# A change to a kernel

A Trainium2 kernel in raw Bass. Each change is traced through the code before it is run; then its result is given, and at the end why.

## The inputs

From the reference program:

~~~python
D_MODEL = 1024
BATCH = 1
SEQ = 512
DEPTH = 2
N_BRANCHES = 4
BRANCH_WIDTH = D_MODEL // 4
HEAD_DIM = 64
N_HEADS = BRANCH_WIDTH // HEAD_DIM
HGRN_CHUNK = 64
IDX_HEADS = 8
IDX_DIM = 32
TOPK_MAX = 256
Q_BLOCK = 128
ROPE_THETA = 10000.0
RWKV_W_LORA = 32
RWKV_A_LORA = 32
RWKV_V_LORA = 32
RWKV_G_LORA = 64
RWKV_COLS = 3 * BRANCH_WIDTH + RWKV_W_LORA + RWKV_A_LORA + RWKV_G_LORA
D_FF = 4 * D_MODEL
NORM_EPS = 1e-6
RWKV_GN_EPS = 64e-5
MASK_VALUE = -1e30
COL_SIZES = (
    BRANCH_WIDTH, BRANCH_WIDTH, BRANCH_WIDTH, BRANCH_WIDTH,
    BRANCH_WIDTH, BRANCH_WIDTH, BRANCH_WIDTH,
    IDX_HEADS * IDX_DIM, IDX_DIM, IDX_HEADS,
    RWKV_COLS,
    BRANCH_WIDTH, BRANCH_WIDTH, BRANCH_WIDTH, N_HEADS,
    N_BRANCHES * D_MODEL,
)
IN_COLS = sum(COL_SIZES)
kernel_name = 'hybrid_gated_hgrn2_dsa_rwkv7_fox'
F32 = jnp.float32
_drawn_inputs = setup_inputs
def setup_inputs(seed: int = 0) -> dict:
    key = jax.random.key(seed)
    ks = jax.random.split(key, 32)
    W = BRANCH_WIDTH
    def nrm(k, shape, scale):
        return scale * jax.random.normal(k, shape, F32)
    def gain(k, n):
        return 1.0 + nrm(k, (DEPTH, n), 0.02)
    return {
        'x': nrm(ks[0], (BATCH, SEQ, D_MODEL), 1.0),
        'norm_mix_pre': gain(ks[1], D_MODEL),
        'norm_mix_post': gain(ks[2], D_MODEL),
        'norm_mlp_pre': gain(ks[3], D_MODEL),
        'norm_mlp_post': gain(ks[4], D_MODEL),
        'w_in': nrm(ks[5], (DEPTH, D_MODEL, IN_COLS), D_MODEL ** -0.5),
        'w_branch': nrm(ks[6], (DEPTH, N_BRANCHES, W, D_MODEL), W ** -0.5),
        'w_out': nrm(ks[7], (DEPTH, D_MODEL, D_MODEL), D_MODEL ** -0.5),
        'hgrn_lb_logits': nrm(ks[8], (DEPTH, W), 1.0),
        'hgrn_norm_w': gain(ks[9], HEAD_DIM),
        'fox_f_bias': 2.0 + nrm(ks[10], (DEPTH, N_HEADS), 0.5),
        'rwkv_mu': jax.random.uniform(ks[11], (DEPTH, RWKV_COLS), F32),
        'rwkv_w0': -3.0 + nrm(ks[12], (DEPTH, W), 1.0),
        'rwkv_w2': nrm(ks[13], (DEPTH, RWKV_W_LORA, W), 0.5 * RWKV_W_LORA ** -0.5),
        'rwkv_a0': nrm(ks[14], (DEPTH, W), 0.5),
        'rwkv_a2': nrm(ks[15], (DEPTH, RWKV_A_LORA, W), RWKV_A_LORA ** -0.5),
        'rwkv_g2': nrm(ks[16], (DEPTH, RWKV_G_LORA, W), RWKV_G_LORA ** -0.5),
        'rwkv_k_k': 0.85 + nrm(ks[17], (DEPTH, W), 0.05),
        'rwkv_k_a': 1.0 + nrm(ks[18], (DEPTH, W), 0.05),
        'rwkv_r_k': nrm(ks[19], (DEPTH, N_HEADS, HEAD_DIM), 0.1),
        'rwkv_ln_w': gain(ks[20], W),
        'rwkv_ln_b': nrm(ks[21], (DEPTH, W), 0.02),
        'rwkv_v0': nrm(ks[22], (DEPTH - 1, W), 0.5),
        'rwkv_v1': nrm(ks[23], (DEPTH - 1, W, RWKV_V_LORA), W ** -0.5),
        'rwkv_v2': nrm(ks[24], (DEPTH - 1, RWKV_V_LORA, W), RWKV_V_LORA ** -0.5),
        'w_up': nrm(ks[25], (DEPTH, D_MODEL, D_FF), D_MODEL ** -0.5),
        'w_down': nrm(ks[26], (DEPTH, D_FF, D_MODEL), D_FF ** -0.5),
    }
def setup_inputs(seed=0):
    import zlib
    import numpy as np
    out = dict(_drawn_inputs(seed))
    spreads = {}
    factors = {'norm_mlp_pre': 2.72,
     'norm_mlp_post': 2.907,
     'hgrn_norm_w': 13.517,
     'rwkv_ln_w': 19.107,
     'rwkv_ln_b': 18.539,
     'norm_mix_post': 2.749,
     'fox_f_bias': 5.521,
     'rwkv_r_k': 4.058}
    for name, (base, spread) in spreads.items():
        noise = np.random.default_rng([zlib.crc32(name.encode()), seed]).standard_normal(out[name].shape)
        drawn = base * np.exp(spread * noise) if base else spread * noise
        out[name] = jnp.asarray(drawn.astype(out[name].dtype))
    for name, factor in factors.items():
        out[name] = (out[name] * factor).astype(out[name].dtype)
    return out
~~~

## The kernel

This version passes the check below. Parts that the changes do not touch are left out, as marked.

~~~python
import numpy as np
import concourse.bass as bass
from concourse import mybir
from contextlib import ExitStack
LAYERS, T, D = 2, 512, 1024
P = 128
KT = D // P
W = D // 4
HD = 64
H = W // HD
NT = T // P
FT = W // P
# ... lines 13 to 68 left out
SLOT = [slot_of(c) for c in range(CHUNKS)]
# ... lines 70 to 83 left out
def schedule():
    reach, taken, gated = {}, {}, {}
    at = 0
    def place(key, steps, limit):
        nonlocal at
        at = max(at, min(at + steps, END[INDEX[limit]]))
        reach[key], taken[key], gated[key] = at, at - TAKE_LAG, at - GATE_LAG
# ... lines 91 to 93 left out
        at = max(at, end)
# ... lines 95 to 97 left out
    for lv in range(8):
# ... lines 99 to 114 left out
    for i in range(16):
        for n in range(2):
            place(("b_att", i, n), FILL["b_att"][n][i % 2], ("gate1", 3))
            taken[("b_att", i, n)] = held
    all_of("C", ("gate1", 3))
# ... lines 120 to 134 stand in the diff
    for i in range(4):
        place(("d_prep", i), FILL["d_prep"][i], ("gate3", 3))
    taken[("d_prep", 3)] = at
    held = at
    for i in range(16):
        for n in range(2):
            place(("d_att", i, n), FILL["d_att"][n], ("gate3", 3))
            taken[("d_att", i, n)] = held
    all_of("branches", ("branch3", KT - 1))
    all_of("rest", ("out", KT - 1))
# ... lines 145 to 151 stand in the diff
for name, n in (("pre", 8), ("post", 8), ("mpre", 8), ("mpost", 8), ("hgw", 1), ("lb0", 2), ("lb1", 2),
                ("foxb", 1), ("mu", 7), ("w0", 2), ("a0", 2), ("kk", 2), ("ka", 2), ("rk", 2), ("lnw", 2),
# ... lines 154 to 165 left out
LEVELS = [2 ** i for i in range(7)]
NM = len(LEVELS) * P + (len(LEVELS) - 1) * HD
def constants():
# ... lines 169 to 174 left out
    def rot(dim):
        half, r = dim // 2, j % dim
# ... lines 177 to 191 left out
    m, low = np.zeros((P, len(LEVELS), P), np.float32), np.zeros((P, len(LEVELS) - 1, HD), np.float32)
    for k, n in enumerate(LEVELS):
        same = i // (2 * n) == j // (2 * n)
        m[:, k] = same & (i % (2 * n) < n) & (j % (2 * n) >= n)
        if 2 * n <= HD:
            low[:, k] = np.tile(m[0:HD, k, 0:HD].T, (2, 1))
# ... lines 198 to 208 left out
    def at(self, layer, k):
        return self.handle, layer * self.per_layer + k
    def up(self, times=1):
        self.count += times
        return self.handle, 1
def trunk_kernel(nc, x_in, wproj, wmerge, wrest, par_in, con_in, mask_in, rope_in, out):
# ... lines 215 to 217 left out
    MUL, ADD, SUB = ALU.mult, ALU.add, ALU.subtract
    ctx = ExitStack()
    with ctx:
        def sb(name, shape, dt=f32):
            return ctx.enter_context(nc.sbuf_tensor(name, shape, dt))
# ... lines 223 to 230 left out
        def signal(name, per_layer):
            signals.append(Signal(ctx.enter_context(nc.semaphore(name)), name, per_layer))
            return signals[-1]
# ... lines 234 to 248 left out
        slab = sb("slab", [P, 20, FT * T])
# ... lines 250 to 255 left out
        y_f = nc.alloc_sbuf_tensor_at("y_f32", [P, 4, FT * T], f32, offset=y0)
# ... lines 257 to 268 left out
        rstd = sb("rstd", [P, T])
        small = sb("small", [P, T])
        iw = sb("iw", [P, NT, IH])
        st = sb("st", [P, FT, HD])
        lb = sb("lb", [P, 2, FT])
        col = sb("col", [P, 8, 8])
# ... lines 275 to 277 left out
        ps = [ctx.enter_context(nc.psum_tensor(f"bank{i}", [P, 512], f32)) for i in range(8)]
        def S(i, half=None):
            v = slab[:, i, :].rearrange("p (t n) -> p t n", t=FT)
            return v if half is None else v[:, half, :]
        def C(name, lo=0, hi=P, n=P):
            return con[lo:hi, CC[name]:CC[name] + n]
# ... lines 284 to 287 left out
        def heads(ap):
            return ap.rearrange("p (h t) -> p h t", t=P)
        def over_heads(ap):
            return ap[:, None, :].to_broadcast([P, H, P])
        def over_pair(ap):
            return ap[:, None, :].to_broadcast([P, 2 * H, P])
        def halves(ap, n, half):
            return ap.rearrange("p (b two n) -> p b two n", two=2, n=n)[:, :, half, :]
        def packed(ap, n):
            return ap.rearrange("p (b n) -> p b n", n=n)
        def level_half(k, n):
            v = halves(msk[:, k * P:(k + 1) * P], n, 1)
            return v[:, None, :, :].to_broadcast([P, H, P // (2 * n), n])
        def level(k):
            return over_heads(msk[:, k * P:(k + 1) * P])
        def lower_level(k):
            m = len(LEVELS) * P + k * HD
            return msk[:, m:m + HD]
        def eyes(n):
# ... lines 307 to 316 stand in the diff
        v2w = par[0:32, NPAR + 320:NPAR + 576]
        once = ctx.enter_context(nc.semaphore("tables_loaded"))
# ... lines 319 to 327 left out
        carrier = ctx.enter_context(nc.semaphore("wait_carrier"))
# ... lines 329 to 336 left out
        act_took = signal("act_took_dense", ACT0)
        dve_took = signal("dve_took_dense", DVE0 + 16 * QUARTERS)
        relu_done = signal("relu_ready", 8 * QUARTERS)
        hid_hi = signal("hidden_hi_ready", 8 * QUARTERS)
        dve_step = signal("dve_step", 182)
        act_step = signal("act_step", 9)
        in_sq = signal("entry_squared", 2 * KT)
        entry_added = signal("entry_squares_added", 1)
        o_sq = signal("out_squared", KT + 4)
# ... lines 346 to 426 left out
        c_til = signal("c_operands_ready", 1)
# ... lines 428 to 440 stand in the diff
        c_uu = signal("c_solution_taken", NT)
        c_y = signal("c_outputs_ready", NT)
        c_yu = signal("c_outputs_taken", NT)
        c_s = signal("c_state_update_ready", NT)
        c_st = signal("c_state_ready", NT + 1)
        c_sum = signal("c_state_summed", NT)
# ... lines 447 to 531 left out
        def _(pe):
# ... lines 533 to 535 left out
            for L in layers():
# ... lines 537 to 807 left out
                for t in range(FT):
                    pe.wait_ge(*c_sq.at(L, t + 1))
                    mm(ps[4 + t][:, :], C("blk"), S(5, t), start=True, stop=True).then_inc(*c_ss.up())
                dense(("c_prep", 0))
                for t in range(FT):
# ... lines 813 to 815 left out
                    mm(ps[6 + t][:, :], C("blk"), S(0, t), start=True, stop=True).then_inc(*c_ss.up())
# ... lines 817 to 819 left out
                for src in (8, 5, 14):
                    for half in range(2):
                        if n_tr >= 4:
                            pe.wait_ge(*(c_trv if n_tr % 2 else c_tru).at(L, 1))
# ... lines 824 to 829 left out
                pe.wait_ge(*c_tru.at(L, 2))
                pe.wait_ge(*c_trv.at(L, 2))
                RT, AA, KK, BB = S(6), S(7), S(8), S(5)
                tm = [slab[:, i, :].rearrange("p (c n) -> p c n", c=NT) for i in (1, 2, 4)]
                MTm, RBm, RKm, X_, XT_, R_ = c_halves
                def pairwise(c, a_, b_, banks, col0, last=True):
                    cs = slice(c * P, (c + 1) * P)
                    for t in range(FT):
                        for side in range(2):
                            lo = side * HD
                            ins = mm(banks[side][:, col0 + t * P:col0 + (t + 1) * P],
# ... lines 841 to 987 stand in the diff
                dense(("c_norm", 0))
                for t in range(FT):
                    pe.wait_ge(*c_csq.at(L, t + 1))
                    if t == 0:
                        pe.wait_ge(*c_st.at(L, NT + 1))
                    mm(ps[6 + t][:, :], C("blk"), S(5, t), start=True, stop=True).then_inc(*c_var.up())
                dense(("c_norm", 1))
# ... lines 995 to 1100 left out
        def _(act):
            fn = act.activation
            def link(ins, sig=act_step):
                ins.then_inc(*sig.up())
                act.wait_ge(*sig.at(L, sig.count))
# ... lines 1106 to 1134 left out
            for L in layers():
# ... lines 1136 to 1170 left out
                def take(place_):
                    take_steps(TAKEN_TO[place_], REACH[place_] - TAKE_LAG)
# ... lines 1173 to 1351 left out
                if L:
                    act.wait_ge(*c_vh.at(0, 1))
                    fn(S(11, 0)[0:32, :], ps[5][0:32, :], ACT.Copy).then_inc(*c_vhc.up())
# ... lines 1355 to 1375 left out
                fn(col[:, 3, :], col[:, 4, :], ACT.Exp, scale=-fade).then_inc(*c_exd.up())
                if L == 0:
                    fn(v1st[:, :, :].rearrange("p t n -> p (t n)"), slab[:, 14, :], ACT.Copy)
                take("c_start")
                take(("c_prep", 0))
                tmf = [slab[:, i, :] for i in (1, 2, 4)]
                for n_tr in (0, 2, 4):
                    act.wait_ge(*c_tr.at(L, n_tr + 1))
# ... lines 1384 to 1413 stand in the diff
                    fn(rhs_[:, :, 1, :], ps[4][:, 0:P].rearrange("p (t v) -> p t v", v=HD), ACT.Copy).then_inc(*c_bu.up())
                    take(("c_out", c, 0))
                    act.wait_ge(*c_u.at(L, c + 1))
                    fn(R_[:, 256:512], ps[5][:, 0:256], ACT.Copy).then_inc(*c_uu.up())
                    take(("c_out", c, 1))
# ... lines 1419 to 1425 stand in the diff
                    fn(S(5, t), S(3, t), ACT.Square).then_inc(*c_csq.up())
                take(("c_norm", 1))
# ... lines 1428 to 1431 left out
                take("D")
# ... lines 1433 to 1436 left out
                fn(s5, s5, ACT.Ln, bias=C("ones", SM_F, SM_F + H, 1)).then_inc(*d_ln.up())
                take(("d_prep", 0))
                for h in range(H):
                    act.wait_ge(*d_bc.at(L, h + 1))
                    fn(S(14 + h // 2, h % 2), ps[4 + h][:, :], ACT.Copy).then_inc(*d_bcu.up())
# ... lines 1442 to 1446 left out
                def out_taken(m, n=None):
# ... lines 1448 to 1454 left out
                    fn(tmp[:, m % 4, cols] if m else rstd[:, :], b_, ACT.Square).then_inc(*o_sq.up())
                    if n != 0:
                        fn(mix[:, m, cols], b_, ACT.Copy).then_inc(*act_took.up())
# ... lines 1458 to 1461 left out
                for m in range(4, KT):
                    act.wait_ge(*merged.at(L, 2 * KT + m + 1))
                    fn(u[0][:, m, :], acc[:, m, :], ACT.Copy).then_inc(*m_hi.up())
# ... lines 1465 to 1606 left out
        def _(dve):
            tt, ts, stt = dve.tensor_tensor, dve.tensor_scalar, dve.scalar_tensor_tensor
            def link(ins, sig=dve_step):
                ins.then_inc(*sig.up())
                dve.wait_ge(*sig.at(L, sig.count))
# ... lines 1612 to 1631 left out
            dve.tensor_copy(ident_r, C("ident"))
# ... lines 1633 to 1637 left out
            for L in layers():
                def carry_wait():
                    dve.sem_inc(carrier, 1)
# ... lines 1641 to 1674 left out
                def gated(place_):
                    gated_to(GATED_TO[place_])
# ... lines 1677 to 1897 left out
                def top_k(masked, probs):
                    top = {1: col[:, 0, :], 2: col[:, 3, :], 3: col[:, 4, :]}
# ... lines 1900 to 1929 left out
                for t in range(FT):
                    carry_wait()
# ... lines 1932 to 1970 left out
                link(dve.memset(st[:, :, :], 0.0), c_st)
                gated(("c_prep", 1))
                X_, XT_ = c_halves[3:5]
                for n_tr in (1, 3, 5):
# ... lines 1975 to 1983 stand in the diff
                    pair = pairs.rearrange("p (m t two n) -> p m t two n", m=2, two=2, n=P)
                    mask = C(name)[:, None, None, :].to_broadcast([P, 2, FT, P])
                    tt(pair[:, :, :, side, :], bank_[:, :].rearrange("p (m t n) -> p m t n", m=2, n=P), mask, MUL).then_inc(*c_mu.up())
# ... lines 1987 to 2050 stand in the diff
                link(ins, c_cen)
                dve.wait_ge(*c_var.at(L, 2))
                for t in range(FT):
                    ins = ts(S(5, t), ps[6 + t][:, :], 1.0 / HD, GN_EPS, MUL, ADD)
# ... lines 2055 to 2075 left out
                carry_wait()
# ... lines 2077 to 2232 left out
~~~

## The check

Each version is built for the chip and then run in the instruction-level simulator with its race detector on. The run must end, and the outputs must be finite and agree with the reference within bounds. A version can fail by a data race, a semaphore race, a deadlock, NaN or inf, wrong values, a read of memory that it has not written, or a refusal by the build. The simulator fills memory that was never written with NaN and refuses most reads of bytes that still belong to an earlier tile. The race detector takes semaphore waits and drains, with what follows from them, as order. Queue order serves between TensorE's matmuls and transposes, except in the row-tile case below; on another engine it does not order a compute instruction's write after an earlier compute instruction's read, whatever the distance. It also counts as data races, when nothing orders them, two engines on one PSUM bank and 32-partition quadrant, reads included; two matmuls from different row tiles of one tiling mode into one bank and quadrant; and two Pool instructions in which different Q7 cores both read or both write the same 16 partitions, the cores being counted from each operand's start partition. A wait on an engine's compute instruction covers its earlier compute instructions. Most reads of SBUF or PSUM bytes last written under another tensor's name are refused, padding included.

## Change 1, to the kernel above

~~~diff
--- before.py
+++ after.py
@@ -120,15 +120,14 @@
     place("c_start", FILL["c_start"], ("gate2", 2))
     for i in range(2):
         place(("c_prep", i), FILL["c_prep"][i], ("gate2", 2))
-    for g in range(NT // 2):
+    for n in range(2):
+        place(("c_mask", n), FILL["c_mask"][n], ("gate2", 2))
+    for lv in range(1, 7):
         for n in range(2):
-            place(("c_mask", g, n), FILL["c_mask"][n], ("gate2", 2))
-        for lv in range(1, 7):
-            for n in range(2):
-                place(("c_level", g, lv, n), FILL["c_level"][n], ("gate2", 2))
-        for c in (2 * g, 2 * g + 1):
-            for i in range(4 - c % 2):
-                place(("c_out", c, i), FILL["c_out"][c % 2][i], ("gate2", 2))
+            place(("c_level", lv, n), FILL["c_level"][n], ("gate2", 2))
+    for c in range(NT):
+        for i in range(4 - (c == NT - 1)):
+            place(("c_out", c, i), FILL["c_out"][i], ("gate2", 2))
     for i in range(2):
         place(("c_norm", i), FILL["c_norm"], ("dv", 1))
     all_of("D", ("gate2", 3))
@@ -145,7 +144,7 @@
     return reach, taken, gated
 TAKE_LAG, GATE_LAG = 4, 2
 FILL = {"a_level": (8, 8, 8, 8, 8, 8, 8, 8), "a_keys": 2, "a_chunk": 2, "a_norm": 4, "b_rope": (8, 4, 4, 3, 3, 3, 3), "b_ix": 1, "b_topk": (5, 6),
-        "b_att": ((1, 1), (1, 0)), "c_start": 4, "c_prep": (16, 13), "c_mask": (2, 3), "c_level": (2, 2), "c_out": ((1, 1, 2, 2), (1, 1, 0)), "c_norm": 4,
+        "b_att": ((1, 1), (1, 0)), "c_start": 4, "c_prep": (16, 13), "c_mask": (2, 3), "c_level": (2, 2), "c_out": (2, 2, 3, 3), "c_norm": 4,
         "d_prep": (20, 10, 5, 5), "d_att": (1, 1)}
 REACH, TAKEN_TO, GATED_TO = schedule()
 PC, _n = {}, 0
@@ -307,10 +306,10 @@
             return C("eye2", n=HD)[:, None, :].to_broadcast([P, n, HD])
         def half(i):
             return slab[:, i // 2, (i % 2) * T:(i % 2 + 1) * T]
-        c_lt = [half(24), rstd[:, :]]
-        c_halves = [half(25), half(26), half(27), half(28), y_f[:, 0, :], half(31)]
-        c_turned = half(29)
-        c_pps = [slab[:, 9, 0:T], y_f[:, 2, 0:T]]
+        c_lt = [half(24), rstd[:, :], half(6), half(7)]
+        c_halves = [half(25), half(26), half(27), slab[:, 14, :], [y_f[:, 0, :], slab[:, 9, :]], half(31)]
+        c_turned = slab[:, 10, :]
+        c_pps = [slab[:, 11, :], y_f[:, 2, :]]
         c_pairs = [slab[:, 12, :], slab[:, 13, :]]
         lora = par[:, NPAR:NPAR + 256]
         v1w = par[:, NPAR + 256:NPAR + 320].rearrange("p (t n) -> p t n", t=FT)
@@ -428,13 +427,13 @@
         c_tr = signal("c_transposed", 6)
         c_tru = signal("c_transposes_taken_even", 3)
         c_trv = signal("c_transposes_taken_odd", 3)
-        c_m = signal("c_pairwise_ready", 6 * NT)
-        c_mu = signal("c_pairwise_masked", 7 * NT)
-        c_x1 = signal("c_inverse_started", NT // 2)
-        c_pp = signal("c_level_product_ready", 6 * NT // 2)
-        c_ppu = signal("c_level_product_masked", 6 * NT // 2)
-        c_xx = signal("c_level_inverse_ready", 11 * NT // 2)
-        c_xxu = signal("c_level_inverse_taken", 11 * NT // 2)
+        c_m = signal("c_pairwise_ready", 10 + 4 * (NT - 1))
+        c_mu = signal("c_pairwise_masked", 12 + 6 * (NT - 1))
+        c_x1 = signal("c_inverse_started", 1)
+        c_pp = signal("c_level_product_ready", 6)
+        c_ppu = signal("c_level_product_masked", 6)
+        c_xx = signal("c_level_inverse_ready", 11)
+        c_xxu = signal("c_level_inverse_taken", 11)
         c_b = signal("c_rhs_ready", NT)
         c_bu = signal("c_rhs_taken", NT)
         c_u = signal("c_solution_ready", NT)
@@ -841,147 +840,145 @@
                                      a_[lo:lo + HD, t, cs], b_[lo:lo + HD, t, cs], start=True, stop=True)
                             if last and t == FT - 1:
                                 ins.then_inc(*c_m.up())
-                for g in range(NT // 2):
-                    c0, c1 = 2 * g, 2 * g + 1
-                    pairwise(c0, BB, AA, (ps[4], ps[5]), 0, False)
-                    pairwise(c0, KK, AA, (ps[4], ps[5]), 256)
-                    dense(("c_mask", g, 0))
-                    if g:
-                        pe.wait_ge(*c_yu.at(L, c0))
-                        pe.wait_ge(*c_sum.at(L, c0))
+                pairwise(0, BB, AA, (ps[4], ps[5]), 0, False)
+                pairwise(0, KK, AA, (ps[4], ps[5]), 256)
+                dense(("c_mask", 0))
+                pe.wait_ge(*c_tru.at(L, 3))
+                pe.wait_ge(*c_trv.at(L, 3))
+                pairwise(0, BB, RT, (ps[6], ps[7]), 0, False)
+                pairwise(0, KK, RT, (ps[6], ps[7]), 256)
+                pe.wait_ge(*c_mu.at(L, 2))
+                pairwise(1, BB, AA, (ps[4], ps[5]), 0, False)
+                pairwise(2, BB, AA, (ps[4], ps[5]), 256)
+                pe.wait_ge(*c_mu.at(L, 4))
+                for e in range(NT * FT):
+                    t, c = e % FT, e // FT
+                    for side in range(2):
+                        ls = slice(side * HD, (side + 1) * HD)
+                        for r in range(2):
+                            rs, ts_ = slice(r * HD, (r + 1) * HD), slice(c * P + r * HD, c * P + (r + 1) * HD)
+                            ins = mm(ps[6 + side][rs, e * HD:(e + 1) * HD], AA[ls, t, ts_], BB[ls, t, ts_], start=True, stop=True)
+                        if e == NT * FT - 1:
+                            ins.then_inc(*c_m.up())
+                pe.wait_ge(*c_mu.at(L, 8))
+                pairwise(3, BB, AA, (ps[4], ps[5]), 0)
+                dense(("c_mask", 1))
+                pe.wait_ge(*c_mu.at(L, 12))
+                pe.wait_ge(*c_x1.at(L, 1))
+                for lv in range(1, 6):
+                    if lv > 1:
+                        pe.wait_ge(*c_xxu.at(L, 2 * (lv - 1) - 1))
+                    n, half_n, PP = LEVELS[lv], HD // 2, c_pps[lv % 2]
+                    here = [slice(r * HD, (r + 1) * HD) for r in range(2)]
+                    away = here if lv == 1 else here[::-1]
+                    pe.sem_inc(carrier, 1)
+                    for h in range(NT * H):
+                        for r in range(2):
+                            col0 = h % H * P + r * HD
+                            ins = mm(packed(ps[4][away[r], h * half_n:(h + 1) * half_n], n), c_lt[h // H][here[r], col0:col0 + HD],
+                                     halves(X_[here[r], h * HD:(h + 1) * HD], n, 0), start=True, stop=True)
+                    ins.then_inc(*c_pp.up())
+                    dense(("c_level", lv, 0))
+                    pe.wait_ge(*c_ppu.at(L, lv))
+                    if lv > 1:
+                        pe.wait_ge(*c_xxu.at(L, 2 * (lv - 1)))
+                    pe.sem_inc(carrier, 1)
+                    for h in range(NT * H):
+                        hh = slice(h * HD, (h + 1) * HD)
+                        g, h8 = h // (2 * H), h % (2 * H)
+                        XTs = [XT_[g][here[r], h8 * P + r * HD:h8 * P + (r + 1) * HD] if lv == 1 else c_turned[away[r], hh] for r in range(2)]
+                        for r in range(2 if lv < 5 else 1):
+                            ins = mm(packed(ps[5][here[r], h * half_n:(h + 1) * half_n], n), XTs[r],
+                                     halves(PP[away[r], hh], n, 0), start=True, stop=True)
+                        if h == NT * H - 1:
+                            ins.then_inc(*c_xx.up())
+                        for r in range(2):
+                            if lv in (1, 5):
+                                ins = mm(ps[6 + g][here[1 - r if lv == 1 else r], h8 * HD:(h8 + 1) * HD], PP[away[r], hh], XTs[r], start=True, stop=True)
+                            else:
+                                ins = mm(packed(ps[6][away[r], h * half_n:(h + 1) * half_n], n), PP[away[r], hh],
+                                         halves(XTs[r], n, 1), start=True, stop=True)
+                    ins.then_inc(*c_xx.up())
+                    dense(("c_level", lv, 1))
+                top, low = slice(0, HD), slice(HD, P)
+                pe.wait_ge(*c_xxu.at(L, 9))
+                pe.sem_inc(carrier, 1)
+                for h in range(NT * H):
+                    g, h8, hh = h // (2 * H), h % (2 * H), slice(h * HD, (h + 1) * HD)
+                    ins = mm(ps[4 + g][low, h8 * HD:(h8 + 1) * HD], c_lt[h // H][top, h % H * P + HD:h % H * P + P], X_[top, hh], start=True, stop=True)
+                ins.then_inc(*c_pp.up())
+                dense(("c_level", 6, 0))
+                pe.wait_ge(*c_ppu.at(L, 6))
+                pe.wait_ge(*c_xxu.at(L, 10))
+                pe.sem_inc(carrier, 1)
+                for h in range(NT * H):
+                    g, h8, hh = h // (2 * H), h % (2 * H), slice(h * HD, (h + 1) * HD)
+                    ins = mm(ps[6 - g][top, h8 * HD:(h8 + 1) * HD], c_pps[0][low, hh], XT_[g][low, h8 * P + HD:(h8 + 1) * P], start=True, stop=True)
+                ins.then_inc(*c_xx.up())
+                dense(("c_level", 6, 1))
+                for c in range(NT):
+                    cs = slice(c * P, (c + 1) * P)
+                    pe.wait_ge(*c_st.at(L, c + 1))
+                    if c:
+                        pe.wait_ge(*c_mu.at(L, 12 + 6 * c))
+                    parts = [slice(r * HD, (r + 1) * HD) for r in range(2)]
+                    for t in range(FT):
+                        for r in range(2):
+                            for side in range(2):
+                                ls = parts[side]
+                                mm(ps[7 if side == 0 else 4][parts[r], t * HD:(t + 1) * HD],
+                                   AA[ls, t, c * P + r * HD:c * P + (r + 1) * HD], st[ls, t, :], start=t == 0, stop=False)
+                    for t in range(FT):
+                        for side in range(2):
+                            h = 2 * t + side
+                            for r in range(2):
+                                ins = mm(ps[7 if side == 0 else 4][parts[r], t * HD:(t + 1) * HD], MTm[:, h * P + r * HD:h * P + (r + 1) * HD],
+                                         tm[2][:, c, h * HD:(h + 1) * HD], start=False, stop=t == FT - 1)
+                    ins.then_inc(*c_b.up())
+                    dense(("c_out", c, 0))
+                    pe.wait_ge(*c_bu.at(L, c + 1))
+                    pe.wait_ge(*c_xxu.at(L, 11))
+                    for h in range(H):
+                        hs = slice(h * HD, (h + 1) * HD)
+                        for r in range(2):
+                            col0 = (c % 2 * H + h) * P + r * HD
+                            ins = mm(ps[5][parts[r], hs], XT_[c // 2][:, col0:col0 + HD], R_[:, hs], start=True, stop=True)
+                    ins.then_inc(*c_u.up())
+                    dense(("c_out", c, 1))
+                    pe.wait_ge(*c_uu.at(L, c + 1))
+                    pe.sem_inc(carrier, 1)
+                    U_ = R_[:, 256:512]
+                    def pair(t):
+                        for side in range(2):
+                            h = 2 * t + side
+                            yield slice(side * HD, side * HD + HD), slice(h * HD, (h + 1) * HD), slice(h * P, (h + 1) * P)
+                    for t in range(FT):
+                        for ls, hs, hp in pair(t):
+                            mm(ps[6][ls, t * P:(t + 1) * P], st[ls, t, :], RT[ls, t, cs], start=t == 0, stop=False)
+                    for t in range(FT):
+                        ts_ = slice(t * P, (t + 1) * P)
+                        for ls, hs, hp in pair(t):
+                            mm(ps[6][ls, ts_], U_[:, hs], RBm[:, hp], start=False, stop=False)
+                        for ls, hs, hp in pair(t):
+                            ins = mm(ps[6][ls, ts_], tm[2][:, c, hs], RKm[:, hp], start=False, stop=t == FT - 1)
+                    ins.then_inc(*c_y.up())
+                    for t in range(FT):
+                        ts_ = slice(t * HD, (t + 1) * HD)
+                        for ls, hs, hp in pair(t):
+                            mm(ps[7][ls, ts_], tm[1][:, c, hs], U_[:, hs], start=True, stop=False)
+                        for ls, hs, hp in pair(t):
+                            ins = mm(ps[7][ls, ts_], tm[0][:, c, hs], tm[2][:, c, hs], start=False, stop=True)
+                    ins.then_inc(*c_s.up())
+                    if c < NT - 1:
+                        pairwise(c + 1, KK, AA, (ps[4], ps[5]), 0, False)
+                        pairwise(c + 1, BB, RT, (ps[4], ps[5]), 256)
+                        dense(("c_out", c, 2))
+                        pe.wait_ge(*c_yu.at(L, c + 1))
+                        pe.wait_ge(*c_sum.at(L, c + 1))
+                        pairwise(c + 1, KK, RT, (ps[6], ps[7]), 0)
+                        dense(("c_out", c, 3))
                     else:
-                        pe.wait_ge(*c_tru.at(L, 3))
-                        pe.wait_ge(*c_trv.at(L, 3))
-                    pairwise(c0, BB, RT, (ps[6], ps[7]), 0, False)
-                    pairwise(c0, KK, RT, (ps[6], ps[7]), 256)
-                    pe.wait_ge(*c_mu.at(L, 14 * g + 2))
-                    pairwise(c1, BB, AA, (ps[4], ps[5]), 0)
-                    pe.wait_ge(*c_mu.at(L, 14 * g + 4))
-                    for e in range(2 * FT):
-                        t, c = e % FT, c0 + e // FT
-                        for side in range(2):
-                            ls = slice(side * HD, (side + 1) * HD)
-                            for r in range(2):
-                                rs, ts_ = slice(r * HD, (r + 1) * HD), slice(c * P + r * HD, c * P + (r + 1) * HD)
-                                ins = mm(ps[6 + side][rs, e * HD:(e + 1) * HD], AA[ls, t, ts_], BB[ls, t, ts_], start=True, stop=True)
-                            if e == 2 * FT - 1:
-                                ins.then_inc(*c_m.up())
-                    dense(("c_mask", g, 1))
-                    pe.wait_ge(*c_mu.at(L, 14 * g + 8))
-                    pe.wait_ge(*c_x1.at(L, g + 1))
-                    for lv in range(1, 6):
-                        if lv > 1:
-                            pe.wait_ge(*c_xxu.at(L, 11 * g + 2 * (lv - 1) - 1))
-                        n, half_n, PP = LEVELS[lv], HD // 2, c_pps[lv % 2]
-                        here = [slice(r * HD, (r + 1) * HD) for r in range(2)]
-                        away = here if lv == 1 else here[::-1]
-                        pe.sem_inc(carrier, 1)
-                        for h in range(2 * H):
-                            for r in range(2):
-                                col0 = h % H * P + r * HD
-                                ins = mm(packed(ps[4][away[r], h * half_n:(h + 1) * half_n], n), c_lt[h // H][here[r], col0:col0 + HD],
-                                         halves(X_[here[r], h * HD:(h + 1) * HD], n, 0), start=True, stop=True)
-                        ins.then_inc(*c_pp.up())
-                        dense(("c_level", g, lv, 0))
-                        pe.wait_ge(*c_ppu.at(L, 6 * g + lv))
-                        if lv > 1:
-                            pe.wait_ge(*c_xxu.at(L, 11 * g + 2 * (lv - 1)))
-                        pe.sem_inc(carrier, 1)
-                        for h in range(2 * H):
-                            hh = slice(h * HD, (h + 1) * HD)
-                            XTs = [XT_[here[r], h * P + r * HD:h * P + (r + 1) * HD] if lv == 1 else c_turned[away[r], hh] for r in range(2)]
-                            for r in range(2 if lv < 5 else 1):
-                                ins = mm(packed(ps[5][here[r], h * half_n:(h + 1) * half_n], n), XTs[r],
-                                         halves(PP[away[r], hh], n, 0), start=True, stop=True)
-                            if h == 2 * H - 1:
-                                ins.then_inc(*c_xx.up())
-                            for r in range(2):
-                                if lv in (1, 5):
-                                    ins = mm(ps[6][here[1 - r if lv == 1 else r], hh], PP[away[r], hh], XTs[r], start=True, stop=True)
-                                else:
-                                    ins = mm(packed(ps[6][away[r], h * half_n:(h + 1) * half_n], n), PP[away[r], hh],
-                                             halves(XTs[r], n, 1), start=True, stop=True)
-                        ins.then_inc(*c_xx.up())
-                        dense(("c_level", g, lv, 1))
-                    top, low = slice(0, HD), slice(HD, P)
-                    pe.wait_ge(*c_xxu.at(L, 11 * g + 9))
-                    pe.sem_inc(carrier, 1)
-                    for h in range(2 * H):
-                        hh = slice(h * HD, (h + 1) * HD)
-                        ins = mm(ps[4][low, hh], c_lt[h // H][top, h % H * P + HD:h % H * P + P], X_[top, hh], start=True, stop=True)
-                    ins.then_inc(*c_pp.up())
-                    dense(("c_level", g, 6, 0))
-                    pe.wait_ge(*c_ppu.at(L, 6 * g + 6))
-                    pe.wait_ge(*c_xxu.at(L, 11 * g + 10))
-                    pe.sem_inc(carrier, 1)
-                    for h in range(2 * H):
-                        h2, hh = h * P + HD, slice(h * HD, (h + 1) * HD)
-                        ins = mm(ps[6][top, hh], c_pps[0][low, hh], XT_[low, h2:h2 + HD], start=True, stop=True)
-                    ins.then_inc(*c_xx.up())
-                    dense(("c_level", g, 6, 1))
-                    for c in (2 * g, 2 * g + 1):
-                        cs = slice(c * P, (c + 1) * P)
-                        pe.wait_ge(*c_st.at(L, c + 1))
-                        if c % 2:
-                            pe.wait_ge(*c_mu.at(L, 14 * g + 14))
-                        parts = [slice(r * HD, (r + 1) * HD) for r in range(2)]
-                        for t in range(FT):
-                            for r in range(2):
-                                for side in range(2):
-                                    ls = parts[side]
-                                    mm(ps[7 if side == 0 else 4][parts[r], t * HD:(t + 1) * HD],
-                                       AA[ls, t, c * P + r * HD:c * P + (r + 1) * HD], st[ls, t, :], start=t == 0, stop=False)
-                        for t in range(FT):
-                            for side in range(2):
-                                h = 2 * t + side
-                                for r in range(2):
-                                    ins = mm(ps[7 if side == 0 else 4][parts[r], t * HD:(t + 1) * HD], MTm[:, h * P + r * HD:h * P + (r + 1) * HD],
-                                             tm[2][:, c, h * HD:(h + 1) * HD], start=False, stop=t == FT - 1)
-                        ins.then_inc(*c_b.up())
-                        dense(("c_out", c, 0))
-                        pe.wait_ge(*c_bu.at(L, c + 1))
-                        pe.wait_ge(*c_xxu.at(L, 11 * g + 11))
-                        for h in range(H):
-                            hs = slice(h * HD, (h + 1) * HD)
-                            for r in range(2):
-                                col0 = (c % 2 * H + h) * P + r * HD
-                                ins = mm(ps[5][parts[r], hs], XT_[:, col0:col0 + HD], R_[:, hs], start=True, stop=True)
-                        ins.then_inc(*c_u.up())
-                        dense(("c_out", c, 1))
-                        pe.wait_ge(*c_uu.at(L, c + 1))
-                        pe.sem_inc(carrier, 1)
-                        U_ = R_[:, 256:512]
-                        def pair(t):
-                            for side in range(2):
-                                h = 2 * t + side
-                                yield slice(side * HD, side * HD + HD), slice(h * HD, (h + 1) * HD), slice(h * P, (h + 1) * P)
-                        for t in range(FT):
-                            for ls, hs, hp in pair(t):
-                                mm(ps[6][ls, t * P:(t + 1) * P], st[ls, t, :], RT[ls, t, cs], start=t == 0, stop=False)
-                        for t in range(FT):
-                            ts_ = slice(t * P, (t + 1) * P)
-                            for ls, hs, hp in pair(t):
-                                mm(ps[6][ls, ts_], U_[:, hs], RBm[:, hp], start=False, stop=False)
-                            for ls, hs, hp in pair(t):
-                                ins = mm(ps[6][ls, ts_], tm[2][:, c, hs], RKm[:, hp], start=False, stop=t == FT - 1)
-                        ins.then_inc(*c_y.up())
-                        for t in range(FT):
-                            ts_ = slice(t * HD, (t + 1) * HD)
-                            for ls, hs, hp in pair(t):
-                                mm(ps[7][ls, ts_], tm[1][:, c, hs], U_[:, hs], start=True, stop=False)
-                            for ls, hs, hp in pair(t):
-                                ins = mm(ps[7][ls, ts_], tm[0][:, c, hs], tm[2][:, c, hs], start=False, stop=True)
-                        ins.then_inc(*c_s.up())
-                        if c % 2 == 0:
-                            pairwise(c + 1, KK, AA, (ps[4], ps[5]), 0, False)
-                            pairwise(c + 1, BB, RT, (ps[4], ps[5]), 256)
-                            dense(("c_out", c, 2))
-                            pe.wait_ge(*c_yu.at(L, c + 1))
-                            pe.wait_ge(*c_sum.at(L, c + 1))
-                            pairwise(c + 1, KK, RT, (ps[6], ps[7]), 0)
-                            dense(("c_out", c, 3))
-                        else:
-                            dense(("c_out", c, 2))
+                        dense(("c_out", c, 2))
                 pe.wait_ge(*c_yu.at(L, NT))
                 for t in range(FT):
                     mm(ps[4 + t][:, :], C("blk"), S(3, t), start=True, stop=True).then_inc(*c_mean.up())
@@ -1384,30 +1381,31 @@
                     fn(tmf[n_tr // 2][:, 0:T], ps[4 + (n_tr + 2) % 4][:, :], ACT.Copy).then_inc(*c_tru.up())
                 take(("c_prep", 1))
                 X_, XT_, R_ = c_halves[3:6]
+                take(("c_mask", 1))
+                for k_ in range(11):
+                    act.wait_ge(*c_xx.at(L, k_ + 1))
+                    lv = k_ // 2 + 1
+                    n = LEVELS[lv]
+                    if k_ == 10:
+                        for g in range(2):
+                            ins = fn(heads(XT_[g])[0:HD, :, HD:P], packed(ps[6 - g][0:HD, :], HD), ACT.Copy)
+                    elif k_ % 2 == 0:
+                        rs = slice(0, P if lv < 5 else HD)
+                        ins = fn(halves(X_[rs, :], n, 0), packed(ps[5][rs, :], n), ACT.Copy)
+                    elif lv == 1:
+                        for g in range(2):
+                            ins = fn(c_turned[:, g * T:(g + 1) * T], ps[6 + g][:, :], ACT.Copy)
+                    elif lv == 5:
+                        for r in range(2):
+                            rs = slice(r * HD, (r + 1) * HD)
+                            for g in range(2):
+                                ins = fn(heads(XT_[g])[rs, :, rs], packed(ps[6 + g][rs, :], HD), ACT.Copy)
+                    else:
+                        ins = fn(halves(c_turned, n, 1), packed(ps[6][:, :], n), ACT.Copy)
+                    ins.then_inc(*c_xxu.up())
+                    if k_ % 2 or k_ == 10:
+                        take(("c_level", k_ // 2 + 1, 1))
                 for c in range(NT):
-                    g = c // 2
-                    if c % 2 == 0:
-                        take(("c_mask", g, 1))
-                    for k_ in range(11) if c % 2 == 0 else ():
-                        act.wait_ge(*c_xx.at(L, 11 * g + k_ + 1))
-                        lv = k_ // 2 + 1
-                        n = LEVELS[lv]
-                        if k_ == 10:
-                            ins = fn(heads(XT_)[0:HD, :, HD:P], ps[6][0:HD, :].rearrange("p (h n) -> p h n", h=2 * H), ACT.Copy)
-                        elif k_ % 2 == 0:
-                            rs = slice(0, P if lv < 5 else HD)
-                            ins = fn(halves(X_[rs, :], n, 0), packed(ps[5][rs, 0:256], n), ACT.Copy)
-                        elif lv == 1:
-                            ins = fn(c_turned, ps[6][:, :], ACT.Copy)
-                        elif lv == 5:
-                            for r in range(2):
-                                rs = slice(r * HD, (r + 1) * HD)
-                                ins = fn(heads(XT_)[rs, :, rs], packed(ps[6][rs, :], HD), ACT.Copy)
-                        else:
-                            ins = fn(halves(c_turned, n, 1), packed(ps[6][:, 0:256], n), ACT.Copy)
-                        ins.then_inc(*c_xxu.up())
-                        if k_ % 2 or k_ == 10:
-                            take(("c_level", g, k_ // 2 + 1, 1))
                     act.wait_ge(*c_b.at(L, c + 1))
                     rhs_ = R_[:, 0:256].rearrange("p (t two v) -> p t two v", two=2, v=HD)
                     fn(rhs_[:, :, 0, :], ps[7][:, 0:P].rearrange("p (t v) -> p t v", v=HD), ACT.Copy)
@@ -1419,7 +1417,7 @@
                     act.wait_ge(*c_y.at(L, c + 1))
                     fn(S(3)[:, :, c * P:(c + 1) * P], ps[6][:, 0:256].rearrange("p (t n) -> p t n", t=FT), ACT.Copy)\
                         .then_inc(*c_yu.up())
-                    take(("c_out", c, 3 - c % 2))
+                    take(("c_out", c, 3 - (c == NT - 1)))
                 take(("c_norm", 0))
                 act.wait_ge(*c_cen.at(L, 1))
                 for t in range(FT):
@@ -1975,9 +1973,10 @@
                     dve.wait_ge(*c_tr.at(L, n_tr + 1))
                     dve.tensor_copy(slab[:, (1, 2, 4)[n_tr // 2], T:2 * T], ps[4 + (n_tr + 2) % 4][:, :]).then_inc(*c_trv.up())
                 dve.wait_ge(*dense_done.at(L, INDEX[("branch0", KT - 1)] + 1))
-                dve.tensor_copy(packed(X_, HD), eyes(2 * H))
-                dve.tensor_copy(heads(XT_), over_pair(C("ident")))
-                link(dve.tensor_copy(packed(c_pps[1], HD), eyes(2 * H)))
+                dve.tensor_copy(packed(X_, HD), eyes(NT * H))
+                for g in range(2):
+                    dve.tensor_copy(heads(XT_[g]), over_pair(C("ident")))
+                link(dve.tensor_copy(packed(c_pps[1], HD), eyes(NT * H)))
                 def by_parity(ap, par, n=P):
                     return ap.rearrange("p (t two n) -> p t two n", two=2, n=n)[:, :, par, :]
                 def mask_pairs(pairs, side, bank_, name):
@@ -1987,64 +1986,65 @@
                 def mask_one(into, side, bank_, col0, name):
                     mask = C(name)[:, None, :].to_broadcast([P, FT, P])
                     tt(by_parity(into, side), bank_[:, col0:col0 + 256].rearrange("p (t n) -> p t n", n=P), mask, MUL).then_inc(*c_mu.up())
-                for g in range(NT // 2):
-                    gated(("c_mask", g, 0))
-                    for side in range(2):
-                        dve.wait_ge(*c_m.at(L, 12 * g + side + 1))
-                        mask_pairs(c_pairs[0], side, ps[4 + side], "slt")
-                    for side in range(2):
-                        dve.wait_ge(*c_m.at(L, 12 * g + side + 3))
-                        mask_pairs(c_pairs[1], side, ps[6 + side], "sle")
-                    for side in range(2):
-                        dve.wait_ge(*c_m.at(L, 12 * g + side + 5))
-                        mask_one(c_lt[1], side, ps[4 + side], 0, "slt")
-                    for side in range(2):
-                        dve.wait_ge(*c_m.at(L, 12 * g + side + 7))
+                gated(("c_mask", 0))
+                for side in range(2):
+                    dve.wait_ge(*c_m.at(L, side + 1))
+                    mask_pairs(c_pairs[0], side, ps[4 + side], "slt")
+                for side in range(2):
+                    dve.wait_ge(*c_m.at(L, side + 3))
+                    mask_pairs(c_pairs[1], side, ps[6 + side], "sle")
+                for side in range(2):
+                    dve.wait_ge(*c_m.at(L, side + 5))
+                    for k_ in range(2):
+                        mask_one(c_lt[1 + k_], side, ps[4 + side], k_ * 256, "slt")
+                for side in range(2):
+                    dve.wait_ge(*c_m.at(L, side + 7))
+                    carry_wait()
+                    dve.copy_predicated(by_parity(X_, side, HD), lower_level(0)[:, None, :].to_broadcast([P, NT * FT, HD]),
+                                        packed(ps[6 + side][:, :], HD)).then_inc(*c_mu.up())
+                for side in range(2):
+                    dve.wait_ge(*c_m.at(L, side + 9))
+                    mask_one(c_lt[3], side, ps[4 + side], 0, "slt")
+                dve.wait_ge(*c_mu.at(L, 12))
+                for k_ in range(NT):
+                    carry_wait()
+                    ins = dve.copy_predicated(heads(XT_[k_ // 2][:, k_ % 2 * T:(k_ % 2 + 1) * T]), level(0), heads(c_lt[k_]))
+                ins.then_inc(*c_x1.up())
+                for lv in range(1, 7):
+                    dve.wait_ge(*c_pp.at(L, lv))
+                    if lv == 6:
+                        for g in range(2):
+                            ins = dve.tensor_copy(c_pps[0][HD:P, g * T:(g + 1) * T], ps[4 + g][HD:P, :])
+                        ins.then_inc(*c_ppu.up())
+                    else:
                         carry_wait()
-                        dve.copy_predicated(by_parity(X_, side, HD), lower_level(0)[:, None, :].to_broadcast([P, 2 * FT, HD]),
-                                            packed(ps[6 + side][:, 0:256], HD)).then_inc(*c_mu.up())
-                    dve.wait_ge(*c_mu.at(L, 14 * g + 6))
-                    for k_ in range(2):
-                        carry_wait()
-                        ins = dve.copy_predicated(heads(XT_[:, k_ * T:(k_ + 1) * T]), level(0), heads(c_lt[k_]))
-                    ins.then_inc(*c_x1.up())
-                    for lv in range(1, 7):
-                        dve.wait_ge(*c_pp.at(L, 6 * g + lv))
-                        if lv == 6:
-                            dve.tensor_copy(c_pps[0][HD:P, 0:512], ps[4][HD:P, :]).then_inc(*c_ppu.up())
-                        else:
-                            carry_wait()
-                            n = LEVELS[lv]
-                            mask = halves(lower_level(lv), n, 0)[:, None, :, :].to_broadcast([P, 2 * H, HD // 2 // n, n])
-                            dve.copy_predicated(halves(c_pps[lv % 2], n, 0).rearrange("p (h b) n -> p h b n", h=2 * H), mask,
-                                                packed(ps[4][:, 0:256], n).rearrange("p (h b) n -> p h b n", h=2 * H)).then_inc(*c_ppu.up())
-                        if lv != 5:
-                            link(dve.tensor_copy(packed(c_pps[(lv + 1) % 2], HD), eyes(2 * H)))
-                        gated(("c_level", g, lv, 1))
-                    for c in (2 * g, 2 * g + 1):
-                        gated(("c_out", c, 1))
-                        if c == 1:
-                            dve.tensor_copy(packed(X_, HD), eyes(2 * H))
-                            dve.wait_ge(*c_u.at(L, c + 1))
-                            dve.tensor_copy(heads(XT_), over_pair(C("ident")))
-                        dve.wait_ge(*c_s.at(L, c + 1))
-                        for t in range(FT):
-                            ins = tt(st[:, t, :], st[:, t, :], ps[7][:, t * HD:(t + 1) * HD], ADD)
-                        link(ins, c_sum)
-                        for t in range(FT):
-                            ins = ts(st[:, t, :], st[:, t, :], col[:, 3, t * NT + c:t * NT + c + 1], None, MUL)
-                        link(ins, c_st)
-                        gated(("c_out", c, 2))
-                        if c % 2 == 0:
-                            for side in range(2):
-                                dve.wait_ge(*c_m.at(L, 12 * g + side + 9))
-                                mask_one(c_halves[0], side, ps[4 + side], 0, "slt")
-                            for side in range(2):
-                                mask_one(c_halves[1], side, ps[4 + side], 256, "sle")
-                            for side in range(2):
-                                dve.wait_ge(*c_m.at(L, 12 * g + side + 11))
-                                mask_one(c_halves[2], side, ps[6 + side], 0, "sle")
-                            gated(("c_out", c, 3))
+                        n = LEVELS[lv]
+                        mask = halves(lower_level(lv), n, 0)[:, None, :, :].to_broadcast([P, NT * H, HD // 2 // n, n])
+                        dve.copy_predicated(halves(c_pps[lv % 2], n, 0).rearrange("p (h b) n -> p h b n", h=NT * H), mask,
+                                            packed(ps[4][:, :], n).rearrange("p (h b) n -> p h b n", h=NT * H)).then_inc(*c_ppu.up())
+                    if lv < 5:
+                        link(dve.tensor_copy(packed(c_pps[(lv + 1) % 2], HD), eyes(NT * H)))
+                    gated(("c_level", lv, 1))
+                for c in range(NT):
+                    gated(("c_out", c, 1))
+                    dve.wait_ge(*c_s.at(L, c + 1))
+                    for t in range(FT):
+                        ins = tt(st[:, t, :], st[:, t, :], ps[7][:, t * HD:(t + 1) * HD], ADD)
+                    link(ins, c_sum)
+                    for t in range(FT):
+                        ins = ts(st[:, t, :], st[:, t, :], col[:, 3, t * NT + c:t * NT + c + 1], None, MUL)
+                    link(ins, c_st)
+                    gated(("c_out", c, 2))
+                    if c < NT - 1:
+                        for side in range(2):
+                            dve.wait_ge(*c_m.at(L, 10 + 4 * c + side + 1))
+                            mask_one(c_halves[0], side, ps[4 + side], 0, "slt")
+                        for side in range(2):
+                            mask_one(c_halves[1], side, ps[4 + side], 256, "sle")
+                        for side in range(2):
+                            dve.wait_ge(*c_m.at(L, 10 + 4 * c + side + 3))
+                            mask_one(c_halves[2], side, ps[6 + side], 0, "sle")
+                        gated(("c_out", c, 3))
                 dve.wait_ge(*c_mean.at(L, 2))
                 for t in range(FT):
                     ins = stt(S(3, t), ps[4 + t][:, :], -1.0 / HD, S(3, t), MUL, ADD)
~~~

### Trace

1. Hunks in order.
- `schedule()`: the `c_mask` and `c_level` keys lose the group index g. `FILL["c_out"]` becomes `(2, 2, 3, 3)`.
- Buffers: `c_lt` gains slab 3 (`half(6)`, `half(7)`). X_ is all of slab 14, XT_ is `y_f[:, 0]` plus slab 9, `c_turned` is slab 10, and `c_pps` is slab 11 plus `y_f[:, 2]`.
- Signals: new totals for `c_m`, `c_mu`, `c_x1`, `c_pp`, `c_ppu`, `c_xx`, `c_xxu`.
- TensorE: one inversion over 16 heads instead of two over 8, on banks 4 to 7.
- ScalarE: 11 takes once, with wide copies, then the four-chunk loop.
- VectorE: wider resets, masks, predicated copies and levels. The level reset condition changes from `lv != 5` to `lv < 5`, and the g loop is gone.

2. Schedule keys. TensorE asks for `("c_mask", 0)`, `("c_mask", 1)`, `("c_level", lv, n)` for lv 1 to 6, and `("c_out", c, i)` with i up to 3 for c 0 to 2 and up to 2 for c 3. `place` makes exactly these. ScalarE's last take is `3 - (c == NT - 1)`: 3, 3, 3, 2. VectorE's `("c_out", c, 3)` stands under `c < NT - 1`. All keys exist.

3. Does `c_m` reach its waits? A `pairwise` with `last` adds 2. Chunk 0 gives 1,2 on banks 4/5 and 3,4 on banks 6/7. Chunks 1 and 2 together give 5,6. The e loop gives 7,8 at e = 7, and chunk 3 gives 9,10. Each c below 3 adds 4, so the total is 22 = 10 + 4*3. The waits `10 + 4 * c + side + 1` start at 11 for c = 0, and the waits `10 + 4 * c + side + 3` end at 22 for c = 2.

4. `c_mu`: 2 + 2 from `mask_pairs`, 4 from the doubled `mask_one`, 2 from the copies into X_ and 2 for chunk 3 make 12. Three chunks of 6 bring it to 30, the declared 12 + 18. TensorE rewrites banks 4/5 after 2, banks 6/7 after 4, and banks 4/5 again after 8, when VectorE has read both halves. It waits for 12 before level 1.

5. Levels: `c_pp` has 6 increments; `c_xx` has two for each of lv 1 to 5 and one for lv 6, so 11. `c_ppu` has 6, `c_xxu` 11, `c_x1` one. Each equals its new constant.

6. Shapes. At lv 1, n = 2: `ps[4]` columns h*32 for h up to 15 end at 512. The mask is [P, 16, 16, 2], and `halves(c_pps[1], 2, 0)` has 256 blocks, regrouped 16 by 16. At lv 5, n = 32: `ps[4]` gives 16 blocks and the mask is [P, 16, 1, 32]. `by_parity(X_, side, HD)` gives 8 blocks against 8 in `ps[6 + side]`; block e is head 4c + 2t + side. All agree.

7. Banks at the ends. Level 6 writes banks 4 and 5 after `c_xxu` 9, which released bank 5; `c_ppu` 5 released bank 4. Its second half writes banks 6 and 5 after `c_ppu` 6 and `c_xxu` 10. Chunk 0 then writes banks 7 and 4: bank 7 was released by `c_xxu` 10 and bank 4 by `c_ppu` 6. Bank 5 waits for `c_xxu` 11. Row tiles r = 0 and 1 sharing a bank go to different partition halves, so different quadrants.

8. Slab 14's second half is now overwritten by VectorE at the reset. Could ScalarE's `v1st` copy still be reading it? That copy precedes the first `c_tru` increment, TensorE waits for that before transpose 5, and VectorE waits for `c_tr` 6. That closes it. Slab 3 is read as `c_lt` through level 6, and ScalarE writes S(3) only after `c_y` 1, later on TensorE. Other users of slabs 9, 10 and 11 are in lines left out, so those claims stay open.

9. Resets of `c_pps`: lv 2 resets `c_pps[1]` after `c_pp` 2, which TensorE issues after its lv 1 reads. lv 4 resets it for lv 5. Level 6 writes only the low half of `c_pps[0]`, and only that is read. Dropping the lv 6 reset loses no data, as there is no second group.

10. These resets also go through `link` with its default signal, and that is another count. `def link(ins, sig=dve_step)` increments `dve_step` and then runs `dve.wait_ge(*sig.at(L, sig.count))`. Before, default links here were 1 at the start plus lv 1, 2, 3, 4, 6 in each of two groups: 1 + 10 = 11. After, they are 1 plus lv 1, 2, 3, 4: 5. So `dve_step` loses 6 increments per layer.

11. Is the constant adjusted? `dve_step = signal("dve_step", 182)` is in no hunk. `at` returns `layer * self.per_layer + k`. The passing version needs exactly 182 per layer: with fewer, layer 1's own waits could not be met, and with more they would pass early. Now layer 0 ends at 176.

12. Could anything make up 6? `link(ins, c_sum)`, `link(ins, c_st)` and `link(ins, c_cen)` name other signals. `carry_wait` begins with `dve.sem_inc(carrier, 1)`; its calls in this section fall from 18 to 11 too, so even a hidden step there would not compensate. The gate work behind `gated` is only redistributed over places. No changed line adds a `dve_step` increment.

13. Trip by trip. In layer 0, `at(0, k)` = k, and every wait follows its own increment, ending at 176. The k argument must restart per layer, or the passing version would ask for 182 too many. At the first default link of layer 1 the instruction raises the semaphore to 177, and the wait asks for 182 + 1 = 183. VectorE is the engine that would make the missing six increments, and it stands at that wait. TensorE then stops on a VectorE signal, and ScalarE behind TensorE.

14. The body of `layers()` and any use of the stored signal name are left out. A check of the counts there would stop the same mismatch at build. That is not visible, so the printed lines give the hang.

15. Weighing: the new C-branch counts, shapes and bank orders close, and the unseen users of slabs 9 to 11 are only possible faults. The stale 182 against 176 is certain on every schedule and is met at VectorE's first plain `link` of layer 1. The forecast is a deadlock, with a refusal by a count check at build as the alternative.

Verdict before the run: it deadlocks (chance of passing: 6 in 100).

### Result

The version deadlocked.

~~~text
DeadlockException: Deadlock detected!
simulate(): machine quiescent with 64 timeline(s) still parked — deadlock:
  core 0 I-13313: parked on SemWait { wait: SyncWait { sync_type: semaphore, id: 142, ant_name: Some("sum_of_squares"), wait_mode: sem_ge_imm, wait_value: Some(7), wait_reg: None }, receive_overhead_ns: 8 }
  core 0 I-15217: parked on SemWait { wait: SyncWait { sync_type: semaphore, id: 127, ant_name: Some("weights_hi_ready"), wait_mode: sem_ge_imm, wait_value: Some(149), wait_reg: None }, receive_overhead_ns: 35 }
[cut]
~~~

## Why change 1 failed

Another version passed the same check. Against the failing version:

~~~diff
--- before.py
+++ after.py
@@ -337,7 +337,7 @@
         dve_took = signal("dve_took_dense", DVE0 + 16 * QUARTERS)
         relu_done = signal("relu_ready", 8 * QUARTERS)
         hid_hi = signal("hidden_hi_ready", 8 * QUARTERS)
-        dve_step = signal("dve_step", 182)
+        dve_step = signal("dve_step", 176)
         act_step = signal("act_step", 9)
         in_sq = signal("entry_squared", 2 * KT)
         entry_added = signal("entry_squares_added", 1)
~~~

The cause is a stale per-layer total. In VectorE's C-branch section, default `link` calls step `dve_step`. The old code made 1 + 2 × 5 = 11 of them: one initial reset, then levels 1, 2, 3, 4 and 6 in each of two groups. The new code makes 1 + 4 = 5, because there is one inversion and the condition is `lv < 5`. Layer 0 therefore ends at 182 − 6 = 176, while `signal("dve_step", 182)` stayed.

The rule comes from the code: `at` returns `layer * self.per_layer + k`, so `layer * self.per_layer` must equal the increments of the layers before. At layer 1's first default link, the increment brings the semaphore to 177 while the wait asks for 183. VectorE would have to make the missing six increments and is stopped at that wait. The restart of `count` per layer is inferred, since its line is left out.

The message shows a quiescent machine with 64 parked timelines. It names `sum_of_squares` and `weights_hi_ready` but is cut before any `dve_step` wait; those two are likely downstream of VectorE's stop.

The repair is the single line `signal("dve_step", 176)`. It makes layer 1's waits match real increments, so it is a cure. The Trainium skill's "Debugging Trainium Hangs" lists unsatisfiable semaphore waits as a cause of kernel hangs, so a chip would hang too (not run).

The trace in hindsight. The forecast was right. Steps 10 to 13 decided it: 11 default links against 5, six lost, 176 against 182, then 177 against 183. The repair's constant confirms the count exactly.

Step 13's restart of the count and its placing of the stop rest on the left-out body of `layers()`; the cut message does not print the `dve_step` wait. Step 14's doubt about a count check at build is settled, since the version built and ran into the deadlock. Step 8 left other users of slabs 9, 10 and 11 open; the repaired version passes with the same buffers, so the checker finds no fault there. The trace named no second fault.

To carry over. When a change merges or drops loop trips in a kernel whose waits are `layer * per_layer + k`, recount the increments of every signal the removed code steps, including those reached through a helper's default argument such as `link(ins, sig=dve_step)`, and compare each with its declared total.
